# Attention scores: both heads of a pair in one full-array matmul over a block-diagonal query tile

A Trainium2 kernel in raw Bass, reviewed for correctness before it was run.

## The reference

~~~python
import jax, jax.numpy as jnp
from jax import lax
import numpy as np
D_MODEL = 1024
BATCH = 1
SEQ = 256
DEPTH = 1
DEC_BATCH = 1
DEC_SEQ = 256
PAST_LEN = 128
GRID_W = 64
NA_HEADS = 8
NA_HEAD_DIM = 64
NA_WIDTH = NA_HEADS * NA_HEAD_DIM
NA_ROWS = 8
NA_COLS = 16
NA_KEY_COLS = 2 * NA_COLS
SG_WIDTH = 512
SG_GROUPS = 4
SG_GROUP_DIM = SG_WIDTH // SG_GROUPS
SG_CHUNK = 128
CV_WIDTH = 512
CV_KERNEL = 31
IN_WIDTH = 3 * NA_WIDTH + 2 * SG_WIDTH + 2 * CV_WIDTH
SPLIT_POINTS = (NA_WIDTH, 2 * NA_WIDTH, 3 * NA_WIDTH, 3 * NA_WIDTH + SG_WIDTH,
                3 * NA_WIDTH + 2 * SG_WIDTH, 3 * NA_WIDTH + 2 * SG_WIDTH + CV_WIDTH)
N_BRANCH = 3
N_EXPERTS = 16
N_GROUPS = 4
EXPERTS_PER_GROUP = N_EXPERTS // N_GROUPS
TOP_K = 2
EXPERT_FF = 512
ALPHA = (2 * DEPTH) ** 0.25
BETA = (8 * DEPTH) ** -0.25
LN_EPS = 1e-5
NEG_INF = -1e30
kernel_name = "hybrid_na_sgmlp_conv_moe_encoder"
def layer_norm(x, g, b):
    xf = x.astype(jnp.float32)
    mu = jnp.mean(xf, axis=-1, keepdims=True)
    var = jnp.mean(jnp.square(xf - mu), axis=-1, keepdims=True)
    y = (xf - mu) * lax.rsqrt(var + LN_EPS) * g.astype(jnp.float32) + b.astype(jnp.float32)
    return y.astype(x.dtype)
def neighbourhood_attention(q, k, v, rpb):
    B, L, H, Dh = q.shape
    rows = L // GRID_W
    wr = min(NA_ROWS, rows)
    n_cb = GRID_W // NA_COLS
    r = np.arange(rows)
    key_rows = np.clip(r - wr // 2, 0, rows - wr)[:, None] + np.arange(wr)
    q_cols = np.arange(GRID_W).reshape(n_cb, NA_COLS)
    key_cols = (np.clip(q_cols[:, 0] - NA_COLS // 2, 0, GRID_W - NA_KEY_COLS)[:, None]
                + np.arange(NA_KEY_COLS))
    col_start = np.clip(q_cols - NA_COLS // 2, 0, GRID_W - NA_COLS)
    kc = key_cols[:, None, :]
    col_valid = (kc >= col_start[:, :, None]) & (kc < col_start[:, :, None] + NA_COLS)
    row_off = key_rows - r[:, None] + NA_ROWS - 1
    col_off = np.clip(kc - q_cols[:, :, None] + NA_COLS - 1, 0, 2 * NA_COLS - 2)
    bias = rpb.astype(jnp.float32)[:, row_off[:, None, None, :, None], col_off[None, :, :, None, :]]
    qg = q.reshape(B, rows, n_cb, NA_COLS, H, Dh)
    kg = k.reshape(B, rows, GRID_W, H, Dh)[:, key_rows[:, None, :, None], key_cols[None, :, None, :]]
    vg = v.reshape(B, rows, GRID_W, H, Dh)[:, key_rows[:, None, :, None], key_cols[None, :, None, :]]
    s = jnp.einsum('brjqhd,brjwkhd->bhrjqwk', qg * (Dh ** -0.5), kg).astype(jnp.float32) + bias
    s = jnp.where(col_valid[:, :, None, :], s, NEG_INF)
    p = jax.nn.softmax(s, axis=(-2, -1)).astype(v.dtype)
    o = jnp.einsum('bhrjqwk,brjwkhd->brjqhd', p, vg)
    return o.reshape(B, L, H * Dh)
def token_mixer(x, w_in, b_in, w_gate, b_gate, rpb, w_a_o, sg_ln_g, sg_ln_b, w_s, b_s, w_b_o,
                conv_w, conv_b, cv_ln_g, cv_ln_b, w_c_o, w_o, b_o):
    B, L, D = x.shape
    z = x @ w_in + b_in
    q, k, v, u_sg, v_sg, glu_a, glu_g = jnp.split(z, SPLIT_POINTS, axis=-1)
    hd = (B, L, NA_HEADS, NA_HEAD_DIM)
    a = neighbourhood_attention(q.reshape(hd), k.reshape(hd), v.reshape(hd), rpb) @ w_a_o
    u = jax.nn.gelu(u_sg)
    vs = layer_norm(jax.nn.gelu(v_sg), sg_ln_g, sg_ln_b)
    vs = vs.reshape(B, L // SG_CHUNK, SG_CHUNK, SG_GROUPS, SG_GROUP_DIM)
    sv = jnp.einsum('gts,bnsgc->bntgc', w_s, vs) + b_s.T[:, :, None]
    bb = (u * sv.reshape(B, L, SG_WIDTH)) @ w_b_o
    h = glu_a * jax.nn.sigmoid(glu_g)
    h = lax.conv_general_dilated(h, conv_w[:, None, :], window_strides=(1,), padding='SAME',
                                 dimension_numbers=('NWC', 'WIO', 'NWC'),
                                 feature_group_count=CV_WIDTH) + conv_b
    c = jax.nn.silu(layer_norm(h, cv_ln_g, cv_ln_b)) @ w_c_o
    g = jax.nn.sigmoid((x @ w_gate + b_gate).astype(jnp.float32)).astype(x.dtype)
    g = g.reshape(B, L, N_BRANCH, D)
    merged = g[:, :, 0] * a + g[:, :, 1] * bb + g[:, :, 2] * c
    return merged @ w_o + b_o
def grouped_moe(x, w_router, b_router, w_e1, w_e3, w_e2):
    B, L, D = x.shape
    xt = x.reshape(B * L, D)
    s = jax.nn.sigmoid((xt @ w_router).astype(jnp.float32))
    sb = (s + b_router.astype(jnp.float32)).reshape(-1, N_GROUPS, EXPERTS_PER_GROUP)
    group_score = lax.top_k(sb, TOP_K)[0].sum(-1)
    gmask = jnp.argmax(group_score, axis=-1)[:, None] == jnp.arange(N_GROUPS)
    masked = jnp.where(gmask[:, :, None], sb, -jnp.inf).reshape(-1, N_EXPERTS)
    _, idx = lax.top_k(masked, TOP_K)
    w = jnp.take_along_axis(s, idx, axis=-1)
    w = w / jnp.sum(w, axis=-1, keepdims=True)
    gates = jnp.sum(jax.nn.one_hot(idx, N_EXPERTS, dtype=jnp.float32) * w[..., None], axis=1).astype(x.dtype)
    y = jnp.zeros_like(xt)
    for e in range(N_EXPERTS):
        h = jax.nn.silu(xt @ w_e1[e]) * (xt @ w_e3[e])
        y = y + gates[:, e:e + 1] * (h @ w_e2[e])
    return y.reshape(B, L, D)
def run_trunk(x, emb_ln_g, emb_ln_b, w_in, b_in, w_gate, b_gate, rpb, w_a_o, sg_ln_g, sg_ln_b,
              w_s, b_s, w_b_o, conv_w, conv_b, cv_ln_g, cv_ln_b, w_c_o, w_o, b_o, ln1_g, ln1_b,
              w_router, b_router, w_e1, w_e3, w_e2, ln2_g, ln2_b):
    x = layer_norm(x, emb_ln_g, emb_ln_b)
    for l in range(DEPTH):
        m = token_mixer(x, w_in[l], b_in[l], w_gate[l], b_gate[l], rpb[l], w_a_o[l], sg_ln_g[l], sg_ln_b[l],
                        w_s[l], b_s[l], w_b_o[l], conv_w[l], conv_b[l], cv_ln_g[l], cv_ln_b[l], w_c_o[l],
                        w_o[l], b_o[l])
        x = layer_norm(ALPHA * x + m, ln1_g[l], ln1_b[l])
        f = grouped_moe(x, w_router, b_router, w_e1[l], w_e3[l], w_e2[l])
        x = layer_norm(ALPHA * x + f, ln2_g[l], ln2_b[l])
    return x
def setup_inputs(seed: int = 0) -> dict:
    key = jax.random.key(seed)
    ks = iter(jax.random.split(key, 40))
    def nrm(shape, scale):
        return jax.random.normal(next(ks), shape, jnp.float32) * scale
    D = D_MODEL
    x_prompt = nrm((BATCH, SEQ, D), 1.0)
    x_sample = nrm((DEC_BATCH, DEC_SEQ, D), 1.0)
    emb_ln_g = 1.0 + nrm((D,), 0.02)
    emb_ln_b = nrm((D,), 0.02)
    col_scale = jnp.concatenate([jnp.ones((2 * NA_WIDTH,), jnp.float32),
                                 jnp.full((NA_WIDTH,), BETA, jnp.float32),
                                 jnp.ones((2 * SG_WIDTH + 2 * CV_WIDTH,), jnp.float32)])
    w_in = nrm((DEPTH, D, IN_WIDTH), D ** -0.5) * col_scale
    b_in = nrm((DEPTH, IN_WIDTH), 0.02)
    w_gate = nrm((DEPTH, D, N_BRANCH * D), D ** -0.5)
    b_gate = nrm((DEPTH, N_BRANCH * D), 0.02)
    rpb = nrm((DEPTH, NA_HEADS, 2 * NA_ROWS - 1, 2 * NA_COLS - 1), 0.1)
    w_a_o = nrm((DEPTH, NA_WIDTH, D), NA_WIDTH ** -0.5)
    sg_ln_g = 1.0 + nrm((DEPTH, SG_WIDTH), 0.02)
    sg_ln_b = nrm((DEPTH, SG_WIDTH), 0.02)
    w_s = nrm((DEPTH, SG_GROUPS, SG_CHUNK, SG_CHUNK), 0.5 * SG_CHUNK ** -0.5)
    b_s = 1.0 + nrm((DEPTH, SG_GROUPS, SG_CHUNK), 0.01)
    w_b_o = nrm((DEPTH, SG_WIDTH, D), SG_WIDTH ** -0.5)
    conv_w = nrm((DEPTH, CV_KERNEL, CV_WIDTH), CV_KERNEL ** -0.5)
    conv_b = nrm((DEPTH, CV_WIDTH), 0.02)
    cv_ln_g = 1.0 + nrm((DEPTH, CV_WIDTH), 0.02)
    cv_ln_b = nrm((DEPTH, CV_WIDTH), 0.02)
    w_c_o = nrm((DEPTH, CV_WIDTH, D), CV_WIDTH ** -0.5)
    w_o = nrm((DEPTH, D, D), BETA * D ** -0.5)
    b_o = nrm((DEPTH, D), 0.02)
    ln1_g = 1.0 + nrm((DEPTH, D), 0.02)
    ln1_b = nrm((DEPTH, D), 0.02)
    w_router = nrm((D, N_EXPERTS), D ** -0.5)
    b_router = nrm((N_EXPERTS,), 0.01)
    w_e1 = nrm((DEPTH, N_EXPERTS, D, EXPERT_FF), D ** -0.5)
    w_e3 = nrm((DEPTH, N_EXPERTS, D, EXPERT_FF), D ** -0.5)
    w_e2 = nrm((DEPTH, N_EXPERTS, EXPERT_FF, D), BETA * EXPERT_FF ** -0.5)
    ln2_g = 1.0 + nrm((DEPTH, D), 0.02)
    ln2_b = nrm((DEPTH, D), 0.02)
    return {"x_prompt": x_prompt, "x_sample": x_sample, "emb_ln_g": emb_ln_g, "emb_ln_b": emb_ln_b,
            "w_in": w_in, "b_in": b_in, "w_gate": w_gate, "b_gate": b_gate, "rpb": rpb, "w_a_o": w_a_o,
            "sg_ln_g": sg_ln_g, "sg_ln_b": sg_ln_b, "w_s": w_s, "b_s": b_s, "w_b_o": w_b_o,
            "conv_w": conv_w, "conv_b": conv_b, "cv_ln_g": cv_ln_g, "cv_ln_b": cv_ln_b, "w_c_o": w_c_o,
            "w_o": w_o, "b_o": b_o, "ln1_g": ln1_g, "ln1_b": ln1_b, "w_router": w_router,
            "b_router": b_router, "w_e1": w_e1, "w_e3": w_e3, "w_e2": w_e2, "ln2_g": ln2_g, "ln2_b": ln2_b}
def reference(x_prompt, x_sample, emb_ln_g, emb_ln_b, w_in, b_in, w_gate, b_gate, rpb, w_a_o,
              sg_ln_g, sg_ln_b, w_s, b_s, w_b_o, conv_w, conv_b, cv_ln_g, cv_ln_b, w_c_o, w_o, b_o,
              ln1_g, ln1_b, w_router, b_router, w_e1, w_e3, w_e2, ln2_g, ln2_b):
    weights = (emb_ln_g, emb_ln_b, w_in, b_in, w_gate, b_gate, rpb, w_a_o, sg_ln_g, sg_ln_b,
               w_s, b_s, w_b_o, conv_w, conv_b, cv_ln_g, cv_ln_b, w_c_o, w_o, b_o, ln1_g, ln1_b,
               w_router, b_router, w_e1, w_e3, w_e2, ln2_g, ln2_b)
    y_prompt = run_trunk(x_prompt, *weights)
    y_sample = run_trunk(x_sample, *weights)
    return (y_prompt, y_sample)
_drawn_inputs = setup_inputs
def setup_inputs(seed=0):
    import zlib
    import numpy as np
    out = dict(_drawn_inputs(seed))
    spreads = {}
    factors = {'b_gate': 4.28,
     'rpb': 3.386,
     'sg_ln_g': 8.0,
     'sg_ln_b': 6.225,
     'b_s': 4.319,
     'cv_ln_g': 3.726,
     'cv_ln_b': 3.226,
     'ln2_g': 2.932,
     'ln2_b': 2.769}
    for name, (base, spread) in spreads.items():
        noise = np.random.default_rng([zlib.crc32(name.encode()), seed]).standard_normal(out[name].shape)
        drawn = base * np.exp(spread * noise) if base else spread * noise
        out[name] = __import__('jax').numpy.asarray(drawn.astype(out[name].dtype))
    for name, factor in factors.items():
        out[name] = (out[name] * factor).astype(out[name].dtype)
    return out
~~~

## The kernel before

This version passed the check below.

Parts that the change does not touch are left out, as marked.

~~~python
from contextlib import ExitStack
import concourse.bass as bass
from concourse import mybir
P = 128
F32 = mybir.dt.float32
F32R = mybir.dt.float32r
I32 = mybir.dt.int32
ALU = mybir.AluOpType
ACT = mybir.ActivationFunctionType
AX = mybir.AxisListType
D = 1024
DC = D // P
T = 512
TT = T // P
SEQ = 256
W = 512
WC = W // P
GRID = 64
ROWS = SEQ // GRID
QCOLS = 16
KCOLS = 32
WINDOW = (0, 8, 24, 32)
PATTERN = (0, 1, 1, 2)
SHIFT = (0, -8, -16)
TAPS = 31
HALO = TAPS // 2
EXPERTS = 16
SLOTS = 128
FF = 512
ALPHA = 2.0 ** 0.25
LAST_ORDER = (2, 0, 3, 1)
EPS = 1e-5
QSCALE = 64 ** -0.5
RAW = 6
MORE = 6
RING = RAW + 3 * MORE
SPLIT = 3
M_SPLIT = 4
M_AHEAD = M_SPLIT - 1
LINE = 128
UNIT = 1024
C_IDENT, C_BEFORE, C_IOTA, C_ONES = 0, 128, 256, 384
C_TOKEN = 512
C_HIGHER = 516
C_MASK = 532
C_ALL = C_MASK + 3 * KCOLS
V_IN, V_GATE, V_CONVB, V_CVG, V_CVB, V_EMBG, V_EMBB = 0, 28, 52, 56, 60, 64, 72
V_LN1G, V_LN1B, V_ALL = 80, 88, 96
U_GLU, U_V, U_VSG, U_QK, U_USG = 0, 8, 12, 16, 24
U_MERGE = 28
U_LAST = U_MERGE + 24
U_WO = U_LAST + 12
R_CONV = 2
U_MOE = U_WO + 8
U_OVER = U_MOE + 12 * EXPERTS
# ... lines 56 to 70 left out
def plan_banks():
# ... lines 72 to 87 left out
    for g in range(8):
        b.use(("scores", g), g % 2)
        b.use(("probsT", g), 2)
        b.use(("attended", g), 3)
# ... lines 92 to 122 left out
def encoder_layer(nc, A, out_prompt, out_sample):
# ... lines 124 to 126 left out
    def sem(name):
        return ctx.enter_context(nc.semaphore(name))
    x0_dram = nc.dram_tensor("x0_scratch", (T, D), F32).ap()
    v_dram = nc.dram_tensor("v_scratch", (T, W), F32).ap()
    rpb_dram = nc.dram_tensor("rpb_scratch", (QCOLS, A["rpb"].shape[1] * A["rpb"].shape[2] * A["rpb"].shape[3]),
                              F32).ap()
    x1_dram = nc.dram_tensor("x1_scratch", (T, D), F32).ap()
    y_dram = nc.dram_tensor("y_scratch", (2 * T, D), F32).ap()
    def sb(stack, name, shape, dt=F32, line=32):
        return stack.enter_context(nc.sbuf_tensor(name, [P] + shape, dt, align_bytes=line))
    raw = sb(ctx, "raw", [RAW, UNIT])
    w_hi = sb(ctx, "w_hi", [SPLIT, UNIT], F32R)
    w_lo = sb(ctx, "w_lo", [SPLIT, UNIT], F32R)
    const = sb(ctx, "const", [C_ALL])
    vec = sb(ctx, "vec", [V_ALL])
    conv_col = sb(ctx, "conv_col", [TAPS, WC])
    stats = sb(ctx, "stats", [TT, 2, 6])
    mv = sb(ctx, "mv", [TT, 2])
    rstd = sb(ctx, "rstd", [TT])
    var_eps = sb(ctx, "var_eps", [TT])
    minus_half = sb(ctx, "minus_half", [TT])
    mu_rstd = sb(ctx, "mu_rstd", [TT])
    overflow = sb(ctx, "overflow", [1], I32)
    neg_max = sb(ctx, "neg_max", [2, 4])
    exp_sum = sb(ctx, "exp_sum", [2, 4])
    exp_inv = sb(ctx, "exp_inv", [2, 4])
    ident = const[:, C_IDENT:C_IDENT + P]
    before = const[:, C_BEFORE:C_BEFORE + P]
    iota = const[:, C_IOTA:C_IOTA + P]
    ones = const[:, C_ONES:C_ONES + P]
    token = const[:, C_TOKEN:C_TOKEN + TT]
    mix = ExitStack()
    xT_hi = sb(mix, "xT_hi", [DC, T], F32R)
    xT_lo = sb(mix, "xT_lo", [DC, T], F32R)
    branch_hi = [sb(mix, f"branch{n}_hi", [WC, T], F32R) for n in range(2)]
    branch_lo = [sb(mix, f"branch{n}_lo", [WC, T], F32R) for n in range(2)]
    conv_in = sb(mix, "conv_in", [WC, 2, SEQ + 2 * HALO])
    conv = sb(mix, "conv", [WC, T])
    early = ExitStack()
    qT = sb(early, "qT", [WC, T])
    kT = sb(early, "kT", [WC, T])
    v_win = sb(early, "v_win", [2, 4, W])
    bias = sb(early, "bias", [WC, 4, P])
    probs = sb(early, "probs", [2, W])
    probsT = sb(early, "probsT", [W])
    vs = sb(early, "vs", [TT, W])
    w_sT = sb(early, "w_sT", [4, P])
    b_s = sb(early, "b_s", [4, P])
    sg_g = sb(early, "sg_g", [W])
    sg_b = sb(early, "sg_b", [W])
    bv = sb(early, "bv", [W])
    bvs = sb(early, "bvs", [W])
    tmp = sb(early, "tmp", [2, W])
    conv_odd = sb(early, "conv_odd", [W])
    zeros = sb(early, "zeros", [P])
    early.close()
    first = ExitStack()
    x_in = sb(first, "x_in", [TT, D])
    rows_v = sb(first, "rows_v", [P])
    rows_c = sb(first, "rows_c", [P])
    w_s = sb(first, "w_s_in", [4, P])
    first.close()
    late = ExitStack()
    mT_hi = sb(late, "mT_hi", [DC, T], F32R)
    mT_lo = sb(late, "mT_lo", [DC, T], F32R)
    branch_hi.append(sb(late, "branch2_hi", [WC, T], F32R))
    branch_lo.append(sb(late, "branch2_lo", [WC, T], F32R))
# ... lines 194 to 280 left out
    psum = [ctx.enter_context(nc.psum_tensor(f"bank{b}", [P, 512], F32)) for b in range(8)]
# ... lines 282 to 287 left out
    rpb_copied = sem("rpb_copied")
    bias_loaded = sem("bias_loaded")
    raw_loaded = [sem(f"raw_loaded{s}") for s in range(RING)]
    first_hi = sem("first_hi")
    hi_cast = sem("hi_cast")
    lo_cast = sem("lo_cast")
    unit_used = sem("unit_used")
    psum_full = [sem(f"psum_full{b}") for b in range(8)]
    psum_free = [sem(f"psum_free{b}") for b in range(8)]
    dve_step = sem("dve_step")
    pool_step = sem("pool_step")
    pool_go = sem("pool_go")
    halo_zero = sem("halo_zero")
    zeros_ready = sem("zeros_ready")
    y_zeroed = sem("y_zeroed")
    last_turned = sem("last_turned")
    last_placed = sem("last_placed")
    last_hi = sem("last_hi")
    final_full = sem("final_full")
    last_scaled = sem("last_scaled")
    last_ready = sem("last_ready")
    x1_reloaded = sem("x1_reloaded")
    var_ready = sem("var_ready")
    rstd_ready = sem("rstd_ready")
    x0_normal = sem("x0_normal")
    x0T_full = sem("x0T_full")
    x0_stored = sem("x0_stored")
    x0T_hi_act = sem("x0T_hi_act")
    x0T_hi_dve = sem("x0T_hi_dve")
    v_stored = sem("v_stored")
    v_windows = sem("v_windows")
    bias_ready = sem("bias_ready")
    max_ready = sem("max_ready")
    exp_done = sem("exp_done")
    probs_ready = sem("probs_ready")
    attn_hi = sem("attn_hi")
    vsg_gelu = sem("vsg_gelu")
    vs_ready = sem("vs_ready")
    gated = sem("gated")
    gated_hi = sem("gated_hi")
    gated_lo = sem("gated_lo")
    conv_ready = sem("conv_ready")
    chunks_summed = sem("chunks_summed")
    centred = sem("centred")
    squared = sem("squared")
    conv_root = sem("conv_root")
    conv_scaled = sem("conv_scaled")
    conv_silu = sem("conv_silu")
    conv_hi = sem("conv_hi")
    conv_lo = sem("conv_lo")
    merged_ready = sem("merged_ready")
    merged_hi = sem("merged_hi")
    merged_lo = sem("merged_lo")
    x0_reloaded = sem("x0_reloaded")
    residual_loaded = sem("residual_loaded")
# ... lines 343 to 371 left out
    def bank(name):
        return psum[banks.at[name][0]]
    def filled(name, i=None):
        b, _, full, unit, units, _, more = banks.at[name]
        if unit is None:
# ... lines 377 to 412 left out
    def tokens_of(t):
        return slice(t * P, (t + 1) * P)
    def grid(row, seq, col, cols):
        return row[:, seq * SEQ:(seq + 1) * SEQ].rearrange("p (r c) -> p r c", c=GRID)[:, :, col:col + cols]
    halo_flat = conv_in[:].rearrange("p c s t -> p (c s t)")
    squares = [halo_flat[:, c * T:(c + 1) * T] for c in range(WC)]
    conv_vare, conv_rstd, conv_newton = conv_ln[:, 0, :], conv_ln[:, 1, :], conv_ln[:, 2, :]
    x1n = [x1n_early[:, 0, :], x1n_early[:, 1, :], x1n_late[:, 0, :], x1n_late[:, 1, :]]
    def column(at):
        return vec[:, at:at + 1]
    def hi_slot(j):
# ... lines 424 to 428 left out
    def unit_of(slot, cols):
        return slot.rearrange("p (c n) -> p c n", n=cols)
    def attended_out(g, h2, rows):
        return bank(("attended", g))[rows, :].rearrange(
            "p (j q) -> p j q", j=4)[:, :, 64 * h2:64 * h2 + 64].rearrange("p j (r c) -> p j r c", r=ROWS)
    def attended_in(tile, g, rows):
        seq = g % 2
        return tile[rows, g // 2, seq * SEQ:(seq + 1) * SEQ].rearrange("p (r j c) -> p j r c", r=ROWS, j=4)
# ... lines 437 to 449 left out
    def _(sp):
        def load(j, source, n, per=0, i=None):
# ... lines 452 to 462 left out
            elif j == U_MOE + 3 * MORE:
                sp.wait_ge(*filled(("x1T", TT - 1, 1)))
                for t in range(TT):
                    sp.wait_ge(x1_ready[t], 1)
# ... lines 467 to 472 left out
        copy, heads, table_row = rpb_dram.shape[1], A["rpb"].shape[2] * A["rpb"].shape[3], A["rpb"].shape[3]
        def load_bias(h2, hp, qr):
            for pat, j in ((0, 0), (1, 1), (2, 3)):
                at = (2 * hp + h2) * heads + (7 - qr) * table_row + 15 + SHIFT[pat]
                source = bass.AP(tensor=rpb_dram.tensor, offset=rpb_dram.offset + at,
                                 ap=[[copy - 1, QCOLS], [table_row, ROWS], [1, KCOLS]])
                rows = slice(64 * h2 + QCOLS * qr, 64 * h2 + QCOLS * (qr + 1))
                sp.dma_start(bias[rows, hp, j, :].rearrange("p (r c) -> p r c", r=ROWS), source).then_inc(
                    bias_loaded, 16)
        for u in range(U_MERGE):
            if u == 6:
                for t in range(TT):
                    sp.wait_ge(x0_normal, t + 1)
                    sp.dma_start(x0_dram[tokens_of(t), :], x_in[:, t, :]).then_inc(x0_stored, 16)
                sp.wait_ge(rpb_copied, 16)
            if 6 <= u < 14:
# ... lines 489 to 494 left out
            if u in (18, 19):
# ... lines 496 to 499 left out
                for j in range(4):
                    sp.dma_start(v_win[:, seq, j, :], v_grid[:, WINDOW[j]:WINDOW[j] + KCOLS, :]).then_inc(
                        v_windows, 16)
            if u in in_chunk:
# ... lines 504 to 552 left out
        def store_out(again):
            for i, t in enumerate(LAST_ORDER):
# ... lines 555 to 558 left out
                else:
                    for k in range(2):
                        cols = slice(k * 512, (k + 1) * 512)
                        sp.wait_ge(last_ready, 4 * again + 2 * (i - 2) + k + 1)
                        sp.dma_start(o[tokens_of(t % 2), cols], x1[:, t, cols]).then_inc(out_stored, 16)
# ... lines 564 to 582 left out
    def _(act):
        act.dma_start(const[:], A["consts"]).then_inc(const_loaded, 16)
        for at, n, a in ((V_IN, 28, "b_in"), (V_GATE, 24, "b_gate"), (V_CONVB, 4, "conv_b"),
                         (V_CVG, 4, "cv_ln_g"), (V_CVB, 4, "cv_ln_b")):
            act.dma_start(rows_v[at:at + n, :], A[a][0].rearrange("(r c) -> r c", c=P)).then_inc(rows_loaded, 16)
# ... lines 588 to 601 left out
        for t in range(TT):
            act.wait_ge(rstd_ready, t + 1)
            act.activation(x_in[:, t, :], x_in[:, t, :], ACT.Identity, scale=rstd[:, t:t + 1],
                           bias=mu_rstd[:, t:t + 1]).then_inc(x0_normal, 1)
        act.wait_ge(*drained("vectors"))
        for c in range(DC + 1):
            if c < DC:
                if c >= WC:
                    act.wait_ge(*drained(("x0T", c - WC)))
                act.wait_ge(*filled(("x0T", c)))
                act.activation(conv[:, c % WC, :], bank(("x0T", c))[:], ACT.Identity, scale=column(V_EMBG + c),
                               bias=column(V_EMBB + c)).then_inc(x0T_full, 1)
            if c % 2:
                act.wait_ge(x0T_full, c)
                act.copy(xT_hi[:, c - 1, :], conv[:, (c - 1) % WC, :]).then_inc(x0T_hi_act, 1)
            if c == 1:
                cast_hi(1)
        def glu(c):
            if c:
                act.wait_ge(*drained(("glu_a", c - 1)))
            act.wait_ge(*filled(("glu_g", c)))
            act.activation(tmp[:, 0, :], bank(("glu_g", c))[:], ACT.Sigmoid,
                           bias=column(V_IN + 24 + c)).then_inc(frees(("glu_g", c)), 1)
        def keys(c):
            act.wait_ge(*filled(("k", c)))
            act.activation(kT[:, c, :], bank(("k", c))[:], ACT.Identity,
                           bias=column(V_IN + 4 + c)).then_inc(frees(("k", c)), 1)
        def queries(c):
            act.wait_ge(*filled(("q", c)))
            for s in range(2):
                tokens = slice(s * SEQ, (s + 1) * SEQ)
                o = act.activation(qT[:, c, tokens].rearrange("p (j r c) -> p r j c", j=4, r=ROWS),
                                   bank(("q", c))[:, tokens].rearrange("p (r j c) -> p r j c", j=4, r=ROWS),
                                   ACT.Identity, bias=column(V_IN + c))
            o.then_inc(frees(("q", c)), 1)
        def exp_rows(g):
            act.wait_ge(max_ready, g + 1)
            for j in range(4):
                key = probs[:, g % 2, j * P:(j + 1) * P]
                o = act.activation(key, key, ACT.Exp, bias=neg_max[:, g % 2, j:j + 1],
                                   accum_out=exp_sum[:, g % 2, j:j + 1])
            o.then_inc(exp_done, 1)
        def copy_probsT(g):
            act.wait_ge(*filled(("probsT", g)))
            if g:
                act.wait_ge(*filled(("attended", g - 1)))
            act.copy(probsT[:], bank(("probsT", g))[:]).then_inc(frees(("probsT", g)), 1)
        def split_attended(g):
            act.wait_ge(*filled(("attended", g)))
            for h2 in range(2):
                rows = slice(64 * h2, 64 * h2 + 64)
                o = act.copy(attended_in(branch_hi[0], g, rows), attended_out(g, h2, rows))
            o.then_inc(attn_hi, 1)
        def gated_chunk_hi(c):
            act.wait_ge(gated, c + 1)
            act.copy(branch_hi[1][:, c, :], tmp[:, c % 2, :]).then_inc(gated_hi, 1)
        for u in range(U_MERGE + 1):
            if u < U_MERGE:
                cast_hi(u + 2)
            if u == U_QK - 1:
                act.wait_ge(x0_stored, 16 * TT)
            if 20 <= u < 28:
                copy_probsT(u - 20)
# ... lines 665 to 679 left out
            if U_USG <= u < U_MERGE:
                c = u - U_USG
                if c >= 2:
                    act.wait_ge(gated_lo, c - 1)
                act.wait_ge(*filled(("usg", c)))
                act.activation(tmp[:, c % 2, :], bank(("usg", c))[:], ACT.Gelu_apprx_tanh,
                               bias=column(V_IN + 12 + c)).then_inc(frees(("usg", c)), 1)
        def open_gate(r, n, d):
            if n < 2 and r:
# ... lines 689 to 693 left out
            name = ("gate", r, n, d)
            act.wait_ge(*filled(name))
            act.activation(gate[:, n if n < 2 else r % 2, d, :], bank(name)[:], ACT.Sigmoid,
                           bias=column(V_GATE + n * DC + 2 * r + d)).then_inc(frees(name), 1)
        def merged_hi_rows(r):
            for c in (2 * r, 2 * r + 1):
                act.wait_ge(merged_ready, c + 1)
                act.copy(mT_hi[:, c, :], merged[:, c, :]).then_inc(merged_hi, 1)
        for r in range(4):
            for n in range(2):
# ... lines 704 to 707 left out
                if r == R_CONV + 1 and n == 0:
                    for c in range(WC):
                        act.wait_ge(conv_scaled, c + 1)
                        act.activation(conv[:, c, :], conv[:, c, :], ACT.Silu, bias=column(V_CVB + c),
                                       scale=column(V_CVG + c)).then_inc(conv_silu, 1)
                open_gate(r, n, 1)
                cast_hi(u + 4)
# ... lines 715 to 737 left out
        def normalise(t):
            act.wait_ge(rstd_ready, 6 + t)
            for half in range(2):
                cols = slice(half * 512, (half + 1) * 512)
                act.activation(x1n[t][:, cols], x1[:, t, cols], ACT.Identity, scale=rstd[:, t:t + 1],
                               bias=mu_rstd[:, t:t + 1]).then_inc(normalised, 1)
        def copy_x1T(t):
            for half in range(2):
                name = ("x1T", t, half)
                act.wait_ge(*filled(name))
                act.copy(x1T[:, 4 * half:4 * half + 4, tokens_of(t)],
                         bank(name)[:].rearrange("p (c n) -> p c n", c=4)).then_inc(frees(name), 1)
        def score(t):
            if t == 0:
                act.wait_ge(*drained("router_bias"))
            act.wait_ge(*filled(("router", t)))
            act.activation(scoresT[0:EXPERTS, tokens_of(t)], bank(("router", t))[0:EXPERTS, tokens_of(t)],
                           ACT.Sigmoid, bias=router_col[0:EXPERTS, 0:1]).then_inc(frees(("router", t)), 1)
        normalise(0)
        normalise(1)
# ... lines 758 to 876 left out
    def _(dve):
# ... lines 878 to 899 left out
        for t in range(TT):
            dve.wait_ge(x_loaded[t], 16)
            row_stats(x_in[:, t, :], t).then_inc(var_ready, 1)
        dve.wait_ge(*filled("vectors"))
        dve.tensor_copy(conv_col[:].rearrange("p t c -> p (t c)"), bank("vectors")[:, V_ALL:V_ALL + TAPS * WC])
        dve.tensor_copy(vec[:], bank("vectors")[:, 0:V_ALL]).then_inc(frees("vectors"), 1)
# ... lines 906 to 948 left out
        def glu(c):
            dve.wait_ge(*filled(("glu_a", c)))
            dve.wait_ge(*drained(("glu_g", c)))
            if c == 0:
# ... lines 953 to 957 left out
        def mask_scores(g):
            dve.wait_ge(*filled(("scores", g)))
            if g == 0:
                dve.wait_ge(bias_ready, 4)
            if g >= 2:
                dve.wait_ge(*filled(("probsT", g - 2)))
            row = probs[:, g % 2, :]
            dve.scalar_tensor_tensor(out=row, in0=bank(("scores", g))[:], scalar=QSCALE,
                                     in1=bias[:, g // 2, :, :].rearrange("p j k -> p (j k)"),
                                     op0=ALU.mult, op1=ALU.add).then_inc(frees(("scores", g)), 1)
            dve.wait_ge(*drained(("scores", g)))
            dve.tensor_reduce(neg_max[:, g % 2, :], row.rearrange("p (j k) -> p j k", j=4), AX.X,
                              ALU.max).then_inc(dve_step, 1)
# ... lines 971 to 990 left out
        for u in range(U_MERGE + 1):
# ... lines 992 to 1001 left out
            if u == 1:
                dve.wait_ge(*filled("w_s"))
                dve.tensor_copy(w_sT[:].rearrange("p g t -> p (g t)"), bank("w_s")[:]).then_inc(frees("w_s"), 1)
            if u == 17:
# ... lines 1006 to 1018 left out
            if u == U_V + 3:
                dve.wait_ge(early_loaded, 16 * 5)
                for t in range(TT):
                    dve.wait_ge(*filled(("v", t)))
                    dve.tensor_tensor(vs[:, t, :], bank(("v", t))[:], bv[:],
                                      ALU.add).then_inc(frees(("v", t)), 1)
            if u == U_VSG + 3:
                dve.wait_ge(v_stored, 16 * TT)
                for t in range(TT):
                    dve.wait_ge(*filled(("vsg", t)))
                    dve.tensor_tensor(vs[:, t, :], bank(("vsg", t))[:], bvs[:], ALU.add).then_inc(
                        frees(("vsg", t)), 1)
# ... lines 1031 to 1037 left out
            if U_USG <= u < U_MERGE:
                c = u - U_USG
                dve.wait_ge(*filled(("spatial", c)))
                if c:
                    dve.wait_ge(gated, c)
# ... lines 1043 to 1054 left out
        def centre():
            dve.wait_ge(*filled("conv_mean"))
            for c in range(WC):
                dve.scalar_tensor_tensor(out=conv[:, c, :], in0=bank("conv_mean")[:], scalar=-1.0 / W,
# ... lines 1059 to 1061 left out
        def variance():
            dve.wait_ge(*filled("conv_var"))
            dve.tensor_scalar(conv_vare, bank("conv_var")[:], 1.0 / W, EPS, ALU.mult, ALU.add).then_inc(
                frees("conv_var"), 1)
# ... lines 1066 to 1079 left out
        def weigh(r, n):
            for d in range(2):
                name = ("branch", r, n, d)
                dve.wait_ge(*filled(name))
                dve.wait_ge(*drained(("gate", r, n, d)))
                out = part[:, d, :] if n else merged[:, 2 * r + d, :]
# ... lines 1086 to 1144 left out
        def add_mixed(n, t):
            name = ("mixed", n, t)
            dve.wait_ge(*filled(name))
            half = x1[:, t, n * 512:(n + 1) * 512]
            dve.tensor_tensor(half, half, bank(name)[:], ALU.add).then_inc(frees(name), 1)
# ... lines 1150 to 1189 left out
        for t in range(TT):
# ... lines 1191 to 1195 left out
            if t == 1:
                dve.wait_ge(*filled("router_bias"))
                dve.tensor_copy(router_col[0:EXPERTS, :], bank("router_bias")[0:EXPERTS, 0:1]).then_inc(
                    frees("router_bias"), 1)
# ... lines 1200 to 1218 left out
        cast_lo(U_MOE)
        dve.wait_ge(*filled("r_s"))
        scores = bank("r_s")[:, 0:TT * EXPERTS].rearrange("p (t g e) -> p t g e", t=TT, g=4)
        dve.tensor_tensor(r_sb[:], scores, per_tile(b_router[:]), ALU.add).then_inc(dve_step, 1)
        dve.tensor_copy(r_s[:], scores).then_inc(frees("r_s"), 1)
        dve.wait_ge(dve_step, step())
        ranks(r_rank[:].rearrange("p t g e -> p (t g) e"), r_beats[:], r_sb[:].rearrange("p t g e -> p (t g) e"))
# ... lines 1226 to 1253 left out
        dve.tensor_copy(info[..., 2], gates[:]).then_inc(dve_step, 1)
        dve.wait_ge(*filled("position"))
        dve.scalar_tensor_tensor(out=position[:], in0=bank("position")[:, 0:64].rearrange("p (t e) -> p t e", t=TT),
                                 scalar=1.0, in1=sel.rearrange("p t g e -> p t (g e)"), op0=ALU.add,
# ... lines 1258 to 1261 left out
        def make_onehot(e, q, b=0):
            slot = position[:, :, e if isinstance(e, int) else bass.ds(e, 1)]
            slot = slot.unsqueeze(2) if isinstance(e, int) else slot
            dve.scalar_tensor_tensor(out=onehot[:, q], in0=slot.to_broadcast([P, TT, SLOTS]), scalar=float(b * SLOTS),
                                     in1=iota_one[:].unsqueeze(1).to_broadcast([P, TT, SLOTS]),
                                     op0=ALU.subtract, op1=ALU.is_equal).then_inc(onehot_ready, 1)
        def slot_tokens(n, q, gathers, lists=None, keep=True):
            dve.wait_ge(*m_filled(M_INFO, n))
            if gathers is not None:
# ... lines 1271 to 1321 left out
        slot_tokens(2, 0, 1)
        def expert(n, q, j, scatters, more=True, per=0, i=None):
            for k in range(12):
                if j + k + M_AHEAD < U_OVER:
# ... lines 1326 to 1387 left out
        def finish(again):
            for i, t in enumerate(LAST_ORDER):
# ... lines 1390 to 1392 left out
                for k in range(2):
                    cols = slice(k * 512, (k + 1) * 512)
                    dve.scalar_tensor_tensor(out=x1[:, t, cols], in0=psum[2 * t + k][:], scalar=mv[:, t, 0:1],
                                             in1=ln2_g[:, cols], op0=ALU.subtract, op1=ALU.mult).then_inc(
                        last_centred, 1)
            for i, t in enumerate(LAST_ORDER[2:], 2):
                dve.wait_ge(last_centred, 2 * TT * again + 2 * i + 2)
                dve.wait_ge(rstd_ready, 10 + TT * again + i)
                for k in range(2):
                    cols = slice(k * 512, (k + 1) * 512)
                    dve.scalar_tensor_tensor(out=x1[:, t, cols], in0=x1[:, t, cols], scalar=rstd[:, t:t + 1],
                                             in1=ln2_b[:, cols], op0=ALU.mult, op1=ALU.add).then_inc(last_ready, 1)
# ... lines 1405 to 1429 left out
    def _(pool):
        for at, a in ((V_LN1G, "ln1_g"), (V_LN1B, "ln1_b")):
            pool.dma_start(rows_v[at:at + DC, :], A[a][0].rearrange("(r c) -> r c", c=P)).then_inc(
                ln1_rows_loaded, 16)
        pool.dma_start(rpb_dram, A["rpb"][0].rearrange("h r c -> (h r c)").partition_broadcast(QCOLS)).then_inc(
            rpb_copied, 16)
        pool.memset(minus_half[:], -0.5).then_inc(pool_step, 1)
        pool.memset(zeros[:], 0.0).then_inc(zeros_ready, 1)
        pool.memset(conv_in[:], 0.0).then_inc(halo_zero, 1)
        pool.wait_ge(pool_step, 1)
        def root(n, t, i=None):
            i = t if i is None else i
            pool.wait_ge(var_ready, (0, 2 * TT, 3 * TT, 4 * TT)[n] + i + 1)
            pool.tensor_tensor(rstd[:, t:t + 1], var_eps[:, t:t + 1], minus_half[:, t:t + 1], ALU.pow).then_inc(
                pool_step, 1)
            pool.wait_ge(pool_step, n * TT + i + (3 if n >= 2 else 2))
            pool.tensor_scalar(mu_rstd[:, t:t + 1], mv[:, t, 0:1], rstd[:, t:t + 1], -1.0, ALU.mult,
                               ALU.mult).then_inc(rstd_ready, 1)
        for t in range(TT):
            root(0, t)
        pool.wait_ge(*drained("vectors"))
        b_in = A["b_in"][0]
        pool.dma_start(bv[:], b_in[2 * W:3 * W].partition_broadcast(P)).then_inc(early_loaded, 16)
        pool.dma_start(bvs[:], b_in[4 * W:5 * W].partition_broadcast(P)).then_inc(early_loaded, 16)
        pool.dma_start(sg_g[:], A["sg_ln_g"][0].partition_broadcast(P)).then_inc(early_loaded, 16)
        pool.dma_start(sg_b[:], A["sg_ln_b"][0].partition_broadcast(P)).then_inc(early_loaded, 16)
        pool.dma_start(b_s[:].rearrange("p g t -> p (g t)"),
                       A["b_s"][0].rearrange("g t -> (g t)").partition_broadcast(P)).then_inc(early_loaded, 16)
        pool.wait_ge(var_ready, 2 * TT)
        pool.tensor_tensor(rstd[:], var_eps[:], minus_half[:], ALU.pow).then_inc(rstd_ready, 1)
        pool.wait_ge(unit_used, U_WO - 1)
        for t in range(TT):
            pool.dma_start(x1[:, t, :], x0_dram[tokens_of(t), :]).then_inc(x0_reloaded, 16)
        pool.dma_start(b_o[:], A["b_o"][0].partition_broadcast(P)).then_inc(residual_loaded, 16)
        pool.dma_start(emb_g[:], A["emb_ln_g"].partition_broadcast(P)).then_inc(residual_loaded, 16)
        pool.wait_ge(unit_used, U_WO)
        pool.dma_start(emb_b[:], A["emb_ln_b"].partition_broadcast(P)).then_inc(residual_loaded, 16)
        pool.wait_ge(unit_used, U_WO + 3)
        for dst, a in ((ln1_g, A["ln1_g"][0]), (ln1_b, A["ln1_b"][0]), (b_router, A["b_router"])):
            pool.dma_start(dst[:], a.partition_broadcast(P)).then_inc(late_loaded, 16)
        pool.dma_start(w_router[:], A["w_router"].rearrange("(c p) e -> p c e", p=P)).then_inc(late_loaded, 16)
        for t in range(TT):
            root(1, t)
        def gather(n, q):
            pool.wait_ge(token_ready, n + 1)
            pool.sem_inc(pool_go, 1)
            pool.indirect_dma_start(out=xg[:, q, :], out_offset=None, in_=x1_dram,
                                    in_offset=bass.IndirectOffsetOnAxis(ap=slot_token[:, q:q + 1], axis=0),
                                    bounds_check=T - 1, oob_is_err=False).then_inc(gathered[q], 16)
        def scatter(n, q):
            for half in range(2):
                pool.wait_ge(*m_drained(M_Y + half, n))
                pool.sem_inc(pool_go, 1)
            pool.wait_ge(rows_ready, n + 1)
            pool.sem_inc(pool_go, 1)
            pool.indirect_dma_start(out=y_dram, out_offset=bass.IndirectOffsetOnAxis(ap=slot_row[:, q:q + 1], axis=0),
# ... lines 1486 to 1544 left out
    def _(pe):
# ... lines 1546 to 1554 left out
            pe.matmul(out, hi_l, hi_r, start=start, stop=False)
            pe.matmul(out, hi_l, lo_r, start=False, stop=False)
            return pe.matmul(out, lo_l, hi_r, start=False, stop=stop)
        def features(j, outs, x_hi, x_lo, per=0, i=None):
            pe.wait_ge(lo_cast, nth(j + 1, per, i))
            hi, lo = unit_of(hi_slot(j), len(outs) * P), unit_of(lo_slot(j), len(outs) * P)
            chunks = UNIT // (len(outs) * P)
            for d, name in enumerate(outs):
                open_bank(name, i)
                cols = slice(d * P, (d + 1) * P)
                for c in range(chunks):
                    o = three(bank(name)[:], hi[:, c, cols], lo[:, c, cols], x_hi[:, c, :], x_lo[:, c, :],
                              c == 0, c == chunks - 1)
            o.then_inc(unit_used, 1)
        def tokens(j, k, last, outs, x_hi, x_lo, choose, per=0, i=None):
            pe.wait_ge(lo_cast, nth(j + 1, per, i))
            hi, lo = unit_of(hi_slot(j), 512), unit_of(lo_slot(j), 512)
            for t, out in enumerate(outs):
                for c in range(2):
                    o = three(out, choose(x_hi[:, 2 * k + c, :], t), choose(x_lo[:, 2 * k + c, :], t), hi[:, c, :],
                              lo[:, c, :], k == 0 and c == 0, last and c == 1)
            o.then_inc(unit_used, 1)
        def scores(g):
            hp, seq = g // 2, g % 2
            open_bank(("scores", g))
            pe.wait_ge(*drained(("q", hp)))
            pe.wait_ge(*drained(("k", hp)))
            for h2 in range(2):
                rows = slice(64 * h2, 64 * h2 + 64)
                for j in range(4):
                    o = pe.matmul(bank(("scores", g))[rows, j * P:(j + 1) * P],
                                  qT[rows, hp, seq * SEQ + 64 * j:seq * SEQ + 64 * (j + 1)],
                                  grid(kT[rows, hp, :], seq, WINDOW[j], KCOLS), start=True, stop=True)
            o.then_inc(fills(("scores", g)), 1)
        def attend(g):
            hp, seq = g // 2, g % 2
            open_bank(("attended", g))
            pe.wait_ge(*drained(("probsT", g)))
            for j in range(4):
                o = pe.matmul(bank(("attended", g))[:, j * P:(j + 1) * P], v_win[:, seq, j, hp * P:(hp + 1) * P],
                              probsT[:, j * P:(j + 1) * P], start=True, stop=True)
            o.then_inc(fills(("attended", g)), 1)
        def in_row(x, t):
            return x[:, tokens_of(t)]
        pe.wait_ge(const_loaded, 16)
        def turn_x0(t, chunks):
            pe.wait_ge(x0_normal, t + 1)
            for c in chunks:
                name = ("x0T", c)
                if t == 0:
                    open_bank(name)
                o = pe.transpose(bank(name)[:, tokens_of(t)], x_in[:, t, c * P:(c + 1) * P], ident)
                if t == TT - 1:
                    o.then_inc(fills(name), 1)
        for t in range(2):
            turn_x0(t, range(DC - 1))
        pe.wait_ge(rows_loaded, 16 * 8)
        pe.wait_ge(ln1_rows_loaded, 16 * 2)
        pe.transpose(bank("vectors")[:, 0:V_ALL], rows_v[0:V_ALL, :], ident[0:V_ALL, 0:V_ALL])
        pe.transpose(bank("vectors")[:, V_ALL:V_ALL + TAPS * WC], rows_c[0:TAPS * WC, :],
# ... lines 1615 to 1638 left out
        for u in range(2, U_MERGE):
            if u < U_V:
                features(u, [("glu_g" if u % 2 else "glu_a", u // 2)], xT_hi, xT_lo)
            elif u < U_VSG:
                if u == U_V:
                    for t in range(TT):
                        open_bank(("v", t))
                tokens(u, u - U_V, u == U_V + 3, [bank(("v", t))[:] for t in range(TT)], xT_hi, xT_lo, in_row)
            elif u < U_QK:
                if u == U_VSG:
                    for t in range(TT):
                        open_bank(("vsg", t))
                tokens(u, u - U_VSG, u == U_VSG + 3, [bank(("vsg", t))[:] for t in range(TT)], xT_hi, xT_lo, in_row)
            elif u < U_USG:
                features(u, [("k" if u % 2 else "q", (u - U_QK) // 2)], xT_hi, xT_lo)
# ... lines 1654 to 1656 left out
            if 18 <= u < 26:
                scores(u - 18)
            if u >= U_USG:
                c = u - U_USG
# ... lines 1661 to 1663 left out
                for t in range(TT):
                    o = pe.matmul(bank(("spatial", c))[:, tokens_of(t)], vs[:, t, c * P:(c + 1) * P], w_sT[:, c, :],
                                  start=True, stop=True)
                o.then_inc(fills(("spatial", c)), 1)
            if 20 <= u < 28:
# ... lines 1669 to 1675 left out
        def conv_mean():
            pe.wait_ge(chunks_summed, 1)
            open_bank("conv_mean")
            pe.matmul(bank("conv_mean")[:], ones, conv_newton, start=True, stop=True).then_inc(fills("conv_mean"), 1)
        def conv_var():
            pe.wait_ge(chunks_summed, 2)
            open_bank("conv_var")
            pe.matmul(bank("conv_var")[:], ones, conv_newton, start=True, stop=True).then_inc(fills("conv_var"), 1)
        def merge(u, r, n):
            for d in range(2):
# ... lines 1686 to 1822 left out
        slots(2, 2, 0)
        def expert(n, q, j, gathers, more=True, per=0, i=None):
            for k in range(4):
                hidden(M_H3, n, q, j + k, k, per, i)
# ... lines 1827 to 1875 left out
        def form_sum(again, n):
            for t in LAST_ORDER:
# ... lines 1878 to 1883 left out
                for half in range(2):
                    place(1, t, half, True).then_inc(final_full, 1)
        pe.wait_ge(last_placed, 2)
        form_sum(0, EXPERTS)
# ... lines 1888 to 1909 left out
_INS = ["x_prompt", "x_sample", "emb_ln_g", "emb_ln_b", "w_in", "b_in", "w_gate", "b_gate", "rpb", "w_a_o",
# ... lines 1911 to 1929 left out
def kernel(**inputs):
# ... lines 1931 to 1936 left out
    for name in _INS + ["consts"]:
        a = constants() if name == "consts" else _np.ascontiguousarray(inputs[name])
        arrays[f"in_{name}_dram"] = a
        args[name] = nc.dram_tensor(f"in_{name}_dram", a.shape, _mybir.dt.from_np(a.dtype), kind="ExternalInput").ap()
    outs = [nc.dram_tensor(f"out_{i}_dram", (1, SEQ, D), F32, kind="ExternalOutput").ap() for i in range(2)]
# ... lines 1942 to 1945 left out
~~~

## The change

The score step now multiplies both heads of a pair in one matmul per column block, using all 128 contraction rows and all 128 output rows, where it used two 64-row matmuls. Queries go into `q_pair`, a two-slot buffer of the same size as the old `qT`. Each head's queries sit on that head's 64 partitions and in its own 64-column block. Pool zeroes the opposite blocks once, early on, so the other head adds nothing, and a slot is refilled only after the scores that used it are finished.

~~~diff
--- before.py
+++ after.py
@@ -162,9 +162,9 @@
     branch_lo = [sb(mix, f"branch{n}_lo", [WC, T], F32R) for n in range(2)]
     conv_in = sb(mix, "conv_in", [WC, 2, SEQ + 2 * HALO])
     conv = sb(mix, "conv", [WC, T])
     early = ExitStack()
-    qT = sb(early, "qT", [WC, T])
+    q_pair = sb(early, "q_pair", [2, 2, 4, 2, GRID])
     kT = sb(early, "kT", [WC, T])
     v_win = sb(early, "v_win", [2, 4, W])
     bias = sb(early, "bias", [WC, 4, P])
     probs = sb(early, "probs", [2, W])
@@ -311,8 +311,9 @@
     rstd_ready = sem("rstd_ready")
     x0_normal = sem("x0_normal")
     x0T_full = sem("x0T_full")
     x0_stored = sem("x0_stored")
+    q_blank = sem("q_blank")
     x0T_hi_act = sem("x0T_hi_act")
     x0T_hi_dve = sem("x0T_hi_dve")
     v_stored = sem("v_stored")
     v_windows = sem("v_windows")
@@ -627,13 +628,17 @@
             act.activation(kT[:, c, :], bank(("k", c))[:], ACT.Identity,
                            bias=column(V_IN + 4 + c)).then_inc(frees(("k", c)), 1)
         def queries(c):
             act.wait_ge(*filled(("q", c)))
+            if c >= 2:
+                act.wait_ge(*filled(("scores", 2 * c - 3)))
             for s in range(2):
                 tokens = slice(s * SEQ, (s + 1) * SEQ)
-                o = act.activation(qT[:, c, tokens].rearrange("p (j r c) -> p r j c", j=4, r=ROWS),
-                                   bank(("q", c))[:, tokens].rearrange("p (r j c) -> p r j c", j=4, r=ROWS),
-                                   ACT.Identity, bias=column(V_IN + c))
+                for h2 in range(2):
+                    rows = slice(64 * h2, 64 * h2 + 64)
+                    o = act.activation(q_pair[rows, c % 2, s, :, h2, :].rearrange("p j (r c) -> p r j c", r=ROWS),
+                                       bank(("q", c))[rows, tokens].rearrange("p (r j c) -> p r j c", j=4, r=ROWS),
+                                       ACT.Identity, bias=column(V_IN + c)[rows, :])
             o.then_inc(frees(("q", c)), 1)
         def exp_rows(g):
             act.wait_ge(max_ready, g + 1)
             for j in range(4):
@@ -1454,8 +1459,12 @@
         pool.dma_start(sg_g[:], A["sg_ln_g"][0].partition_broadcast(P)).then_inc(early_loaded, 16)
         pool.dma_start(sg_b[:], A["sg_ln_b"][0].partition_broadcast(P)).then_inc(early_loaded, 16)
         pool.dma_start(b_s[:].rearrange("p g t -> p (g t)"),
                        A["b_s"][0].rearrange("g t -> (g t)").partition_broadcast(P)).then_inc(early_loaded, 16)
+        pool.wait_ge(x0_stored, 16 * TT)
+        for h2 in range(2):
+            other = q_pair[64 * h2:64 * h2 + 64, :, :, :, 1 - h2, :].rearrange("p b s j q -> p (b s j) q")
+            pool.memset(other, 0.0).then_inc(q_blank, 1)
         pool.wait_ge(var_ready, 2 * TT)
         pool.tensor_tensor(rstd[:], var_eps[:], minus_half[:], ALU.pow).then_inc(rstd_ready, 1)
         pool.wait_ge(unit_used, U_WO - 1)
         for t in range(TT):
@@ -1578,14 +1587,14 @@
             hp, seq = g // 2, g % 2
             open_bank(("scores", g))
             pe.wait_ge(*drained(("q", hp)))
             pe.wait_ge(*drained(("k", hp)))
-            for h2 in range(2):
-                rows = slice(64 * h2, 64 * h2 + 64)
-                for j in range(4):
-                    o = pe.matmul(bank(("scores", g))[rows, j * P:(j + 1) * P],
-                                  qT[rows, hp, seq * SEQ + 64 * j:seq * SEQ + 64 * (j + 1)],
-                                  grid(kT[rows, hp, :], seq, WINDOW[j], KCOLS), start=True, stop=True)
+            if g == 0:
+                pe.wait_ge(q_blank, 2)
+            for j in range(4):
+                o = pe.matmul(bank(("scores", g))[:, j * P:(j + 1) * P],
+                              q_pair[:, hp % 2, seq, j].rearrange("p h q -> p (h q)"),
+                              grid(kT[:, hp, :], seq, WINDOW[j], KCOLS), start=True, stop=True)
             o.then_inc(fills(("scores", g)), 1)
         def attend(g):
             hp, seq = g // 2, g % 2
             open_bank(("attended", g))
~~~

## The check

The check is the build for the chip, then a run in the instruction-level simulator with its race detector on. The run must end, and the outputs must be finite and agree with the reference within bounds. The ways it can end:

A. it passes
B. a data race: two accesses to the same memory (SBUF, PSUM or DRAM) that nothing orders, a PSUM bank conflict among them
C. a semaphore race: a wait that different increments can meet, or an increment or clear that is not ordered with a wait and can change what the wait sees
D. deadlock or hang: instructions wait on each other for ever, whether the build finds the cycle, the simulator stops, or the run times out
E. NaN or inf turns up in an output or on the way
F. wrong values: finite, but they differ from the reference by more than the check allows
G. a read of memory that was never written or still holds another tile's data, or an access out of bounds
H. the build refuses the kernel: no space, an operand or instruction that the hardware rules do not allow, or a check of the builder such as low-precision accumulation
I. the chip stops the program with an error

## The review, before the run

**Space under `q_pair` (least trusted).** `q_pair` holds 2·2·4·2·64 = 2048 floats per partition, exactly what `qT` held. It is the first tensor of `early`. `early.close()` is followed by `first`, whose first tensor is `x_in`, 4·1024 floats. So `q_pair` lies on `x_in[:, 0:2, :]`.

Before the change, the first writer there was ACT in `queries`, behind `filled(("q", c))`. That fill follows every `turn_x0` transpose in PE order. The new first writer is Pool's `pool.memset(other, 0.0)`, and its waits must cover every user of `x_in`, among them:
- DVE `row_stats` reads: covered by the `var_ready` waits in `root(0, t)`.
- ACT's in-place normalise: covered by `x0_normal`, then SP's stores, then `x0_stored`.
- The store DMAs' reads: covered by `pool.wait_ge(x0_stored, 16 * TT)`.
- PE transposes: the only PE-derived wait is `drained("vectors")`. Before the vectors transposes PE has run `turn_x0(t, range(DC - 1))` for t = 0 and 1, which is chunks 0 to 6. Chunk 7 of both tiles comes later in PE order.

SP's stores wait only for `x0_normal`, so `x0_stored` says nothing about PE. The signal covering chunk 7 is the fill of `("x0T", 7)`, which Pool never waits for before the memset.

The bytes do meet. Chunk 7 of tile 0 is floats 896–1023 on all partitions. In `q_pair` that is b=0, s=1, j=3, with h=0 at 896–959 and h=1 at 960–1023. The memset for `h2 = 0` writes 960–1023 on partitions 0–63; the one for `h2 = 1` writes 896–959 on partitions 64–127. Tile 1 repeats this at 1920–2047. PE's read and Pool's write are unordered. The stores may be slow enough for values to come out right, but a detector that follows semaphores should object. The Trainium skill's architecture overview says engines run in parallel and synchronise only through semaphores.

**Slot reuse.** `queries(2)` waits for `scores` 1 and `queries(3)` for `scores` 3, the last readers of slots 0 and 1. PE issues `scores(1)` at u=19 before q chunk 2 at u=20, and `scores(3)` at u=21 before q chunk 3 at u=22. The waits are already implied by `filled(("q", c))` and add no cycle.

**Zero blocks to PE.** Two memsets raise `q_blank` to 2, and PE waits for 2 at `g == 0`. Memset and ACT blocks are disjoint and together cover every element, so no read is uninitialised.

**Semaphores and hang.** `x0_stored` reaches 64 from four stores and is awaited only at 64. SP issues those stores before unit 6, with no dependence on Pool's later work. Nothing resets `q_blank`.

**Drain of q.** Four activations replace two, and the last raises `frees(("q", c))`. ACT is in order, as the old code already assumed.

**Layout.** The write view `p j (r c) -> p r j c` and the PSUM view `p (r j c) -> p r j c` agree with c=16. The stationary view is [128, 128] and the moving view [128, 4, 32]. Output row 64·h+q matches the earlier layout, which the bias uses too. The memset's `(b s j)` merges, since the steps are 1024, 512 and 128.

**Hardware rules.** The half-partition operands start at 0 or 64, with input, output and bias on the same rows. Each output is 128 columns inside one bank.

**PSUM.** Each j writes its own columns with `start=True`, so clearing bits in the bank harms nothing already complete. Bank guards are unchanged.

**Numerics.** The extra 64 products are with zero, and `kT` is finite and fully written for the pair.

**Later reuse.** `mT_hi` covers this space, but its writes follow PE work that follows `q_blank`.

Chances: A 10%, B 82%, C 1%, D 1%, E 1%, F 2%, G 1%, H 2%, I 0%.
Forecast: B.

## The result

The version failed with a data race.

~~~text
RaceCondition: Single-core race (core 0)
WRITE(q_pair) without proper synchronization with prior op READ(x_in) which is PE instruction #31, but this WRITE is only synchronized with PE instructions through #16.
Prior Instruction I-4235 :  PE Matmult wait:S[psum_free7]>=1 out=[dt.float32@bank7_set:[[512, 128], [1, 128]]] in=[dt.float32@const_set:[[628, 128], [1, 128]], dt.float32@x_in_set+896:[[4096, 128], [1, 128]]] start_tensor_calc=True stop_tensor_calc=True is_transpose=True tile_size=(128, 128) tile_position=(0, 0) 
Current Instruction I-3913 :  PL Memset wait:S[x0_stored]>=64 out=[dt.float32@q_pair_set+64:[[2048, 64], [128, 16], [1, 64]]] mode=Const constant=0  update:S[q_blank]++1
~~~

## The repair

A later version passed the same check. Against the failing version:

~~~diff
--- before.py
+++ after.py
@@ -1455,18 +1455,19 @@
         pool.wait_ge(*drained("vectors"))
         b_in = A["b_in"][0]
         pool.dma_start(bv[:], b_in[2 * W:3 * W].partition_broadcast(P)).then_inc(early_loaded, 16)
         pool.dma_start(bvs[:], b_in[4 * W:5 * W].partition_broadcast(P)).then_inc(early_loaded, 16)
         pool.dma_start(sg_g[:], A["sg_ln_g"][0].partition_broadcast(P)).then_inc(early_loaded, 16)
         pool.dma_start(sg_b[:], A["sg_ln_b"][0].partition_broadcast(P)).then_inc(early_loaded, 16)
         pool.dma_start(b_s[:].rearrange("p g t -> p (g t)"),
                        A["b_s"][0].rearrange("g t -> (g t)").partition_broadcast(P)).then_inc(early_loaded, 16)
         pool.wait_ge(x0_stored, 16 * TT)
+        pool.wait_ge(unit_used, 3)
         for h2 in range(2):
             other = q_pair[64 * h2:64 * h2 + 64, :, :, :, 1 - h2, :].rearrange("p b s j q -> p (b s j) q")
             pool.memset(other, 0.0).then_inc(q_blank, 1)
         pool.wait_ge(var_ready, 2 * TT)
         pool.tensor_tensor(rstd[:], var_eps[:], minus_half[:], ALU.pow).then_inc(rstd_ready, 1)
         pool.wait_ge(unit_used, U_WO - 1)
         for t in range(TT):
             pool.dma_start(x1[:, t, :], x0_dram[tokens_of(t), :]).then_inc(x0_reloaded, 16)
         pool.dma_start(b_o[:], A["b_o"][0].partition_broadcast(P)).then_inc(residual_loaded, 16)
~~~

## Why

**The fault.** `q_pair` is the first tensor of `early`, and `x_in` is the first tensor of `first`, which opens after `early.close()`. Both therefore start at the same address. `x_in` has 4·1024 floats per partition and `q_pair` has 2·2·4·2·64 = 2048, so `q_pair` lies on the first two token tiles of `x_in`.

The old `qT` had the same size and place. Its writer was ACT, behind `act.wait_ge(*filled(("q", c)))`. That fill comes late in PE order, after every transpose of `x_in`. The new first writer is `pool.memset(other, 0.0)`, and no wait orders it behind PE's last reads of `x_in`.

Pool reaches the memset behind these waits:
- The `root(0, t)` waits on `var_ready` cover DVE's reads.
- `pool.wait_ge(x0_stored, 16 * TT)` covers the store DMAs and, through `x0_normal`, ACT's in-place normalise.
- `pool.wait_ge(*drained("vectors"))` covers PE only up to the two `vectors` transposes.

**The numbers in the message.** Before the `vectors` transposes, PE runs `turn_x0(t, range(DC - 1))` for two tiles, which is 2·7 = 14 transposes. The two `vectors` transposes make 16, which fits "PE instructions through #16" if transposes are counted from one.

The prior read starts at `x_in_set+896`, 128 columns wide. That is chunk 7 of token tile 0, which `range(DC - 1)` leaves for later. The report places it at #31. The lines that issue it are left out above. A count of 14 more transposes for the other two tiles would give #31, but that is an inference.

The memset is `q_pair_set+64:[[2048, 64], [128, 16], [1, 64]]`, the `h2 = 0` trip. Its eighth run starts at 64 + 7·128 = 960 and ends at 1023, on partitions 0 to 63. The transpose reads 896 to 1023 on all partitions. The bytes overlap, and no wait puts the read first.

By the same arithmetic the `h2 = 1` memset meets columns 896 to 959 on partitions 64 to 127, and chunk 7 of tile 1 is exposed too. The report names only one pair, so those are not shown.

**The repair.** The one added line, `pool.wait_ge(unit_used, 3)`, removes the fault. `unit_used` is raised by the last matmul of a unit in `features` and `tokens`. If units 0 and 1 raise it once each, the third increment comes from `u = 2` of `for u in range(2, U_MERGE)`. A `features` unit with one output there contracts over 1024/128 = 8 chunks, chunk 7 included, for all 512 tokens. It reads those chunks, so they must have been transposed and copied out first. PE matmuls also complete in program order, as the Trainium skill's TensorE page states.

This is a cure: Pool now truly waits for PE's last read of `x_in`. It does not merely hide the accesses from the detector.

The older wait on `x0_stored` must stay. In the lines shown, nothing in the first three units waits for the store DMAs, which also read `x_in`.

The new wait closes no cycle. PE first needs `q_blank` at `scores(0)`, which is at `u = 18`. The later version passed the check.

**Not settled.** Why the value is 3, and whether a smaller one or `filled(("x0T", DC - 1))` would do, is not run. How close the two accesses come in time is not shown either.

## On a chip

Yes, it could do harm: if the memset won, zeros would stand in part of chunk 7 of the normalised input when PE transposed it, and the outputs would be wrong with no error. This rests on the code and on the skill's architecture overview, by which engines run in parallel and only semaphores order them; whether the store DMAs delay the memset enough in practice is not shown.

## The review in hindsight

The review named the cause and chose the right letter. The deciding step was to ask who used these bytes before the new first writer, and then to list the users of `x_in` by engine with the wait that covers each. DVE, ACT and the stores each had one. PE had only `drained("vectors")`.

It then read the bound in `range(DC - 1)` literally: chunks 0 to 6 come before the `vectors` transposes and chunk 7 does not. The byte check followed, with 960–1023 on partitions 0–63 for `h2 = 0`. The report shows the same pair, `x_in_set+896` against `q_pair_set+64`.

It also saw that `x0_stored` "says nothing about PE", which is the point where the change's `x0_stored` wait looks sufficient and is not. The findings on slot reuse, the zero blocks and the layout raised nothing that the repair contradicts, since the repair changed none of those lines.

## What to carry to other kernels

When a buffer gets an earlier first writer, or a writer on another engine, list every reader and writer of the memory that shared its address before, and find the wait that covers each one. A completed DMA store shows that the store has read the bytes, not that another engine reading the same source has finished. Where an engine's work on the bytes is split into parts, check that the semaphore waited on follows the last part that touches the bytes.
